# A change to a kernel

A Trainium2 kernel in Tile. Each change is traced through the code before it is run; then its result is given, and at the end why.

## The reference

~~~python
import numpy as np
def setup_inputs():
    batch, seq_len, vocab = 8, 1024, 8192
    logits = np.random.randn(batch, seq_len, vocab).astype(np.float32)
    labels = np.random.randint(0, vocab, (batch, seq_len)).astype(np.int32)
    return {
        "logits": logits,
        "labels": labels,
    }
def reference(logits: np.ndarray, labels: np.ndarray) -> np.ndarray:
    logits_max = np.max(logits, axis=-1, keepdims=True)
    exp_logits = np.exp(logits - logits_max)
    softmax = exp_logits / np.sum(exp_logits, axis=-1, keepdims=True)
    batch, seq_len, vocab = logits.shape
    one_hot = np.zeros_like(logits)
    batch_idx = np.arange(batch)[:, None]
    seq_idx = np.arange(seq_len)[None, :]
    one_hot[batch_idx, seq_idx, labels] = 1.0
    return (softmax - one_hot).astype(np.float32)
import numpy as _np_drawn
_drawn = setup_inputs
def setup_inputs():
    _np_drawn.random.seed(115843249)
    return _drawn()
~~~

## The kernel

This version passes the check below.

~~~python
from contextlib import ExitStack
import concourse.bass as bass
import concourse.tile as tile
from concourse import mybir
from concourse._compat import with_exitstack
P = 128
G = 2
SLOTS = 3
LOADS = "rrrrr" + "m" * 21 + "rrrrrr"
STORES = "rrrrrrrrrrrrrrrrrrrrrrrrrrrrrrrr"
@with_exitstack
def kernel_body(
    ctx: ExitStack,
    tc: tile.TileContext,
    logits: bass.AP,
    labels: bass.AP,
    out: bass.AP,
):
    nc = tc.nc
    fp32 = mybir.dt.float32
    i32 = mybir.dt.int32
    i16 = mybir.dt.int16
    Act = mybir.ActivationFunctionType
    Alu = mybir.AluOpType
    x_nv = logits.flatten_outer_dims()
    o_nv = out.flatten_outer_dims()
    N, V = x_nv.shape
    T = N // P
    B = T // G
    lab_bp = labels.rearrange("a b -> (a b)").rearrange("(b q) -> b q", q=G * P)
    x_b = x_nv.rearrange("(b p j) v -> b p j v", p=P, j=G)
    o_b = o_nv.rearrange("(b p j) v -> b p j v", p=P, j=G)
    const = ctx.enter_context(tc.tile_pool(name="const", bufs=1))
    psum = ctx.enter_context(tc.tile_pool(name="psum", bufs=1, space=bass.MemoryType.PSUM))
    X = const.tile([P, SLOTS, G, V], fp32)
    lab_raw = const.tile([B, G * P], labels.dtype)
    lab_f = const.tile([B, G, P], fp32)
    ident = const.tile([B, B], fp32)
    lab = const.tile([P, G, B], fp32)
    m, s, r = (const.tile([P, T], fp32, name=n) for n in ("m", "s", "r"))
    iota = psum.tile([P, V], i16)
    lab_ps = iota[:].bitcast(fp32)[:, :T].rearrange("p (j b) -> p j b", j=G)
    with tc.tile_critical():
        sem = tc.alloc_semaphore
        got = [[sem(f"got{i}{q}") for q in range(3)] for i in range(SLOTS)]
        put = [[sem(f"put{i}{q}") for q in range(2)] for i in range(SLOTS)]
        lab_got, dve, act, pe, pool = (sem(n) for n in ("lab_got", "dve", "act", "pe", "pool"))
        count = {}
        def run(engine, waits, counter, method, **operands):
            waits = list(dict.fromkeys(waits))
            for w in waits[:-1]:
                engine.wait_ge(*w)
            instruction = getattr(engine, method)(**operands)
            for w in waits[-1:]:
                instruction._wait_ge(*w)
            step = 16 if method == "dma_start" else 1
            instruction.then_inc(counter, step)
            count[counter.name] = count.get(counter.name, 0) + step
            return counter, count[counter.name]
        w_raw = run(nc.scalar, [], lab_got, "dma_start", out=lab_raw[:], in_=lab_bp)
        w = run(nc.gpsimd, [], pool, "memset", ap=ident[:], constant=0.0)
        w_ident = run(
            nc.gpsimd, [w], pool, "affine_select",
            out=ident[:], in_=ident[:], compare_op=Alu.not_equal, fill=1.0,
            base=0, pattern=[[-1, B]], channel_multiplier=1,
        )
        made = X[:, SLOTS - 1, G - 1, :].bitcast(i16)[:, :V]
        w_made = run(
            nc.gpsimd, [], pool, "iota", out=made, pattern=[[1, V]], base=0, channel_multiplier=0
        )
        step = mybir.dt.size(labels.dtype) // 4
        lab32 = lab_raw[:].bitcast(i32).rearrange("b (p j s) -> b j p s", j=G, s=step)
        w_lab = run(nc.vector, [w_raw], dve, "tensor_copy", out=lab_f[:], in_=lab32[:, :, :, 0])
        for j in range(G):
            w = run(
                nc.tensor, [w_ident, w_lab], pe, "transpose",
                out=lab_ps[:, j, :], in_=lab_f[:, j, :], identity=ident[:],
            )
        w_turned = run(nc.vector, [w], dve, "tensor_copy", out=lab[:], in_=lab_ps)
        w_iota = run(
            nc.vector, [w_turned, w_made], dve, "tensor_scalar",
            out=iota[:].bitcast(i32), in0=made.bitcast(i32), scalar1=0, scalar2=None, op0=Alu.bitwise_or,
        )
        every, rows = slice(0, P), slice(0, G)
        PIECES = {
            "r": [(every, slice(j, j + 1)) for j in range(G)],
            "m": [(slice(0, P, 2), slice(j, j + 1)) for j in range(G)] + [(slice(1, P, 2), rows)],
        }
        def meets(a, b):
            sets = [[set(range(*d.indices(n))) for d, n in zip(p, (P, G))] for p in (a, b)]
            return all(x & y for x, y in zip(*sets))
        loaded, stored, finished = {}, {}, []
        last_made = [((every, slice(G - 1, G)), w_iota)]
        def load(b):
            loaded[b] = []
            before = stored.get(b - SLOTS, last_made if b == SLOTS - 1 else [])
            for q, piece in enumerate(PIECES[LOADS[b]]):
                ps, js = piece
                free = [w for other, w in before if meets(piece, other)]
                w = run(
                    nc.sync, free, got[b % SLOTS][q], "dma_start",
                    out=X[ps, b % SLOTS, js, :], in_=x_b[b, ps, js, :],
                )
                loaded[b].append((piece, w))
        def store(t):
            b, j = divmod(t, G)
            stored.setdefault(b, [])
            for q, piece in enumerate(PIECES[STORES[b]]):
                ps, js = piece
                if js.stop != j + 1:
                    continue
                w = run(
                    nc.scalar, [finished[t]], put[b % SLOTS][q], "dma_start",
                    out=o_b[b, ps, js, :], in_=X[ps, b % SLOTS, js, :],
                )
                stored[b].append((piece, w))
        def row(t):
            return X[:, t // G % SLOTS, t % G, :]
        def row_max(t):
            b, j = divmod(t, G)
            arrived = [w for piece, w in loaded[b] if meets(piece, (every, slice(j, j + 1)))]
            return run(
                nc.vector, arrived, dve, "tensor_reduce",
                out=m[:, t : t + 1], in_=row(t), axis=mybir.AxisListType.X, op=Alu.max, negate=True,
            )
        load(0)
        w_max = row_max(0)
        for t in range(T):
            x = row(t)
            label = lab[:, t % G, t // G : t // G + 1]
            w = run(
                nc.scalar, [w_max], act, "activation",
                out=x, in_=x, func=Act.Exp, bias=m[:, t : t + 1], scale=1.0, accum_out=s[:, t : t + 1],
            )
            w_sum = run(nc.vector, [w], dve, "reciprocal", out=r[:, t : t + 1], in_=s[:, t : t + 1])
            if t + 1 < T:
                if (t + 1) % G == 0:
                    load((t + 1) // G)
                w_max = row_max(t + 1)
            if t > 0:
                store(t - 1)
            n = 1 if t + 1 < T else 2
            cols = [slice(i * V // n, (i + 1) * V // n) for i in range(n)]
            scaled = [
                run(
                    nc.scalar, [w_sum], act, "activation",
                    out=x[:, c], in_=x[:, c], func=Act.Copy, bias=0.0, scale=r[:, t : t + 1],
                )
                for c in cols
            ]
            for c, w in zip(cols, scaled):
                w = run(
                    nc.vector, [w], dve, "scalar_tensor_tensor",
                    out=x[:, c], in0=iota[:, c], scalar=label, in1=x[:, c],
                    op0=Alu.is_equal, op1=Alu.subtract, reverse1=True,
                )
            finished.append(w)
        store(T - 1)
        for b in range(B - SLOTS, B):
            for _, w in stored[b]:
                nc.scalar.wait_ge(*w)
_INS = ['logits', 'labels']
_OUTS = [((8, 1024, 8192), 'float32')]
def kernel(**inputs):
    import numpy as _np
    import concourse.bacc as _bacc
    import concourse.tile as _tile
    from concourse import mybir as _mybir
    from concourse.bass_utils import run_bass_kernel_spmd as _run
    nc = _bacc.Bacc("TRN2", target_bir_lowering=False, num_devices=1)
    arrays, args = {}, []
    for name in _INS:
        a = _np.ascontiguousarray(inputs[name])
        if a.dtype.kind in "iu":
            a = a.astype(_np.int64)
        arrays[f"in_{name}_dram"] = a
        args.append(nc.dram_tensor(f"in_{name}_dram", a.shape, _mybir.dt.from_np(a.dtype), kind="ExternalInput").ap())
    for i, (shape, dtype) in enumerate(_OUTS):
        dt = _mybir.dt.from_np(_np.dtype(dtype))
        args.append(nc.dram_tensor(f"out_{i}_dram", shape, dt, kind="ExternalOutput").ap())
    with _tile.TileContext(nc) as tc:
        kernel_body(tc, *args)
    r = _run(nc, [arrays], core_ids=[0])
    got = tuple(r.results[0][f"out_{i}_dram"] for i in range(len(_OUTS)))
    return got[0]
~~~

## The check

Each version is built for the chip and then run in the instruction-level simulator with its race detector on. The run must end, and the outputs must be finite and agree with the reference within bounds. A version can fail by a data race, a semaphore race, a deadlock, NaN or inf, wrong values, a read of memory that it has not written, or a refusal by the build. The simulator fills memory that was never written with NaN and refuses most reads of bytes that still belong to an earlier tile. Tile gives a tile its slot at its first write; tiles of one tag take their slots in the order in which the code first writes them, while other ready work may be reordered; a deadlock over slots is found when the kernel is built.

## Change 1, to the kernel above

~~~diff
--- before.py
+++ after.py
@@ -7,7 +7,6 @@
 G = 2
 SLOTS = 3
 LOADS = "rrrrr" + "m" * 21 + "rrrrrr"
-STORES = "rrrrrrrrrrrrrrrrrrrrrrrrrrrrrrrr"
 @with_exitstack
 def kernel_body(
     ctx: ExitStack,
@@ -102,18 +101,14 @@
                     out=X[ps, b % SLOTS, js, :], in_=x_b[b, ps, js, :],
                 )
                 loaded[b].append((piece, w))
-        def store(t):
+        def store(t, w, c=slice(0, V)):
             b, j = divmod(t, G)
-            stored.setdefault(b, [])
-            for q, piece in enumerate(PIECES[STORES[b]]):
-                ps, js = piece
-                if js.stop != j + 1:
-                    continue
-                w = run(
-                    nc.scalar, [finished[t]], put[b % SLOTS][q], "dma_start",
-                    out=o_b[b, ps, js, :], in_=X[ps, b % SLOTS, js, :],
-                )
-                stored[b].append((piece, w))
+            piece = (every, slice(j, j + 1))
+            w = run(
+                nc.scalar, [w], put[b % SLOTS][j], "dma_start",
+                out=o_b[b, :, j, c], in_=X[:, b % SLOTS, j, c],
+            )
+            stored.setdefault(b, []).append((piece, w))
         def row(t):
             return X[:, t // G % SLOTS, t % G, :]
         def row_max(t):
@@ -138,8 +133,8 @@
                     load((t + 1) // G)
                 w_max = row_max(t + 1)
             if t > 0:
-                store(t - 1)
-            n = 1 if t + 1 < T else 2
+                store(t - 1, finished[t - 1])
+            n = 1 if t + 1 < T else 4
             cols = [slice(i * V // n, (i + 1) * V // n) for i in range(n)]
             scaled = [
                 run(
@@ -148,14 +143,15 @@
                 )
                 for c in cols
             ]
-            for c, w in zip(cols, scaled):
+            for i, (c, w) in enumerate(zip(cols, scaled)):
                 w = run(
                     nc.vector, [w], dve, "scalar_tensor_tensor",
                     out=x[:, c], in0=iota[:, c], scalar=label, in1=x[:, c],
                     op0=Alu.is_equal, op1=Alu.subtract, reverse1=True,
                 )
+                if n > 1 and i % 2 == 1:
+                    store(t, w, slice(cols[i - 1].start, c.stop))
             finished.append(w)
-        store(T - 1)
         for b in range(B - SLOTS, B):
             for _, w in stored[b]:
                 nc.scalar.wait_ge(*w)
~~~

### Trace

1. The diff in order:
 - The constant `STORES` is removed.
 - `store(t)` becomes `store(t, w, c=slice(0, V))`. It makes one DMA per call on `put[b % SLOTS][j]`, from `X[:, b % SLOTS, j, c]` to `o_b[b, :, j, c]`, and appends one entry to `stored[b]`.
 - The steady call becomes `store(t - 1, finished[t - 1])`, and the last trip's `n` goes from 2 to 4, touching the column slices of X and the `act` and `dve` counts.
 - The last row is stored inside the column loop in two DMAs. `store(T - 1)` is removed, and the closing wait loop is untouched.

2. Sizes. N = 8192, so T = 64 and B = 32. X holds 3*2*8192*4 = 196608 bytes per partition, and the diff does not change that. No tile is added and no tag changes.

3. Removal of `STORES`. Its only reader was the old `store`, in `PIECES[STORES[b]]`. `PIECES` is still read by `load` through `LOADS`. Every entry of `STORES` was "r", so the old code stored row j on semaphore q = j with the piece `(every, slice(j, j + 1))`. The new `piece` and `put[...][j]` match for each b, and `put` has 2 semaphores per slot, which covers j in 0..1.

4. Operands of the new DMA. The source `X[:, slot, j, c]` has shape [128, 8192], and the destination `o_b[b, :, j, c]` has the same shape [128, 8192]. For the last row each half is [128, 4096] on both sides. Both are fp32, the partitions come from dim 0, and the last dim is contiguous. They are legal for a DMA issued from `nc.scalar`.

5. First trips. At t = 0 no store is made. At t = 1, `load(1)` was already issued at t = 0+1 = 1, where (t+1) % 2 == 0 gives `load(1)`, and then `store(0, finished[0])` runs. It waits on the `dve` value of row 0's `scalar_tensor_tensor`, since `finished[0]` was appended at the end of trip 0. `put[0][0]` goes to 16.

6. Middle trip: does a load still wait for every store of its slot? `load(b)` is issued at t = 2b-1 and reads `stored.get(b - SLOTS)`. For b = 10 that is t = 19 and `stored[7]`, rows 14 and 15, whose stores were issued at t = 15 and 16. Both entries exist. An "m" load of odd partitions covers both rows, so `meets` is true for both and it waits for `put[1][0]` and `put[1][1]`. An even-partition piece of row j meets only row j's entry. This closes on `free = [w for other, w in before if meets(piece, other)]`.

7. Semaphore order in steady state. `put[1][1]` is raised by batches 1, 4, ..., 28 before the end, ten DMAs of 16, reaching 160. Batch 10's store follows its own computation, which follows `load(10)`'s arrival, which waited for batch 7's store on the same semaphore. So only one store per semaphore is in flight there, and each target value belongs to one DMA.

8. Last trip, computation. At t = 63, b = 31, j = 1, slot 31 % 3 = 1, and `n` = 4 gives columns 0-2047, 2048-4095, 4096-6143 and 6144-8191. Four Copy activations are queued on ScalarE, each with `w_sum`. Then VectorE handles each quarter, waiting for that quarter's own `act` value. `label` and `iota` were written at the start by VectorE, and `iota` is read by VectorE alone, so no bank gains a second engine.

9. Do the early stores block the queue for ever? ScalarE's order is: store of row 62, four Copies, first half store, second half store, closing waits. The first half store waits on the `dve` value of quarter 1, which needs only Copies 0 and 1, already ahead of it. The second needs quarter 3. No wait points to a later ScalarE instruction, so there is no deadlock.

10. Does the half store race with data? For i = 1 the slice is `slice(cols[0].start, cols[1].stop)` = 0-4095. The wait is on quarter 1's `dve` value. The Trainium skill's PSUM page says the VectorE queue is strict FIFO, and that counter has already counted quarter 0. The other VectorE writes go to 4096-8191, disjoint. For i = 3 the slice is 4096-8191. The output halves are disjoint too.

11. Semaphores of the two half stores. Both calls have t = 63, so both take `put[1][1]`. The count before is 160 from step 7. The first DMA returns (put[1][1], 176), the second (put[1][1], 192). Does anything order the second's start after the first's completion? Its waits are `[w]`, only the `dve` value of quarter 3. Nothing waits on 176 before it is issued, so both may be in flight together.

12. Who waits on 176? `stored[31]` holds three entries: row 62 on `put[1][0]` at 176, the first half on `put[1][1]` at 176, and the second half on `put[1][1]` at 192. The closing loop `for _, w in stored[b]: nc.scalar.wait_ge(*w)` issues all three. Does queue order on ScalarE make 176 belong to the first half? The Trainium skill's DMA page states that completion is not FIFO per issuing engine, and that with two DMAs in flight on one semaphore a wait for the earlier one's total can pass with increments from the later one. So `put[1][1] >= 176` can be met by either half's increments, or by a mix of them.

13. Is it harmless because 192 is waited next? Reaching 192 does need both DMAs in full, so the data has landed by the kernel's end. The values would be right. But the wait at 176 stands in the program, with two unordered increments able to satisfy it, which is what a race detector on semaphores looks for.

14. Remaining closing waits. For b = 29, slot 2, each semaphore is waited at 160. For b = 30, slot 0, each at 176. Each has its own single DMA in flight, so these are clean.

15. Weighing. Shapes, data order, slot reuse and queue progress all hold. The one fault is `put[1][1]` shared by the two halves of row 63, with a wait at 176 before the one at 192. The sharing is present on every run, as no line orders the halves. The forecast is a report of a semaphore race; the leftover doubt is whether the detector accepts the 176 wait because 192 follows it.

Verdict before the run: it fails with a semaphore race (chance of passing: 12 in 100).

### Result

The version failed with a semaphore race.

~~~text
SemaphoreRace: Activation (I-631) waits for semaphore $112 put11 >= 176, which can be met by Activation (I-621) (incremented it to 176) and also by Activation (I-624) (incremented it to 192): on hardware the wait may pass after either.
~~~

## Trying a fix

Steps 11 and 12 found it: put11 is `put[1][1]`, I-621 is row 63's first half (176), I-624 its second (192), and I-631 the closing wait at 176. The second half needs its own semaphore, which keeps both early stores and a separate wait for each.

~~~diff
--- before.py
+++ after.py
@@ -43,5 +43,5 @@
         sem = tc.alloc_semaphore
         got = [[sem(f"got{i}{q}") for q in range(3)] for i in range(SLOTS)]
-        put = [[sem(f"put{i}{q}") for q in range(2)] for i in range(SLOTS)]
+        put = [[sem(f"put{i}{q}") for q in range(G + 1)] for i in range(SLOTS)]
         lab_got, dve, act, pe, pool = (sem(n) for n in ("lab_got", "dve", "act", "pe", "pool"))
         count = {}
@@ -106,5 +106,5 @@
             piece = (every, slice(j, j + 1))
             w = run(
-                nc.scalar, [w], put[b % SLOTS][j], "dma_start",
+                nc.scalar, [w], put[b % SLOTS][j if c.start == 0 else G], "dma_start",
                 out=o_b[b, :, j, c], in_=X[:, b % SLOTS, j, c],
             )
~~~

Only the second half has `c.start` above 0, so it alone raises `put[1][2]`, to 16, and the first half alone takes `put[1][1]` from 160 to 176. `stored[31]` waits on both. Three semaphores are added, 23 in all here, a small risk. Data order is unchanged: each half waits for its VectorE writes, and the halves are disjoint. A fault hidden behind this report is the main doubt. Chance of passing: 94 in 100.

The patched version passed the check.

The run confirms the cause: with one store per semaphore in flight, no closing wait can be met by another DMA. The patched version was not run on a chip. The fault is cured, with no order added between the halves, and both early stores stay. The cost is three more semaphores, of which only `put[1][2]` is raised; those of the other two slots go unused. The code shows no other place to mend.

## Why change 1 failed

A wait for at least a count is safe from an increment that it does not count if that increment is ordered after the wait, or after the increments that it counts. The second half store was ordered after neither. The rule is how the race detector treats such waits, and the Trainium skill's DMA page gives the ground in hardware.

A chip would likely be unharmed (not run): nothing touches the row between the closing wait at the lower total and the one at 192, and 192 needs both halves in full. Before the change, one DMA per row gave each final total a single source.

The trace in hindsight. The forecast was right and its cause is the reported one. Steps 11 and 12 decided it, and steps 6, 7 and 14 hold on a recount of the load, the ten earlier stores and the closing totals. Step 15's doubt, whether the later wait at 192 excuses the earlier one, is settled by the message: it does not. The patched version leaves step 13's view of the landed data untested, as the halves no longer share a semaphore; by arithmetic that view holds. No step rested on left-out lines.

To carry over. When several DMAs raise one semaphore, as when one store is split, list every wait on that semaphore, closing loops included, and check that each increment that a wait does not count is ordered after that wait or after the increments that it counts.
